# A change to a kernel

A Trainium2 kernel in raw Bass. Each change is traced through the code before it is run; then its result is given, and at the end why.

## The inputs

From the reference program:

~~~python
D_MODEL = 1024
BATCH = 1
SEQ = 256
DEPTH = 2
GRID_W = 64
CTX_LEN = 256
N_BRANCH = 3
GLA_HEADS = 4
GLA_DK = 64
GLA_DV = 128
GLA_GATE_RANK = 16
GLA_GATE_NORM = 16.0
GLA_CHUNK = 64
MLA_HEADS = 8
MLA_Q_LORA = 256
MLA_KV_LORA = 128
MLA_NOPE = 64
MLA_ROPE = 32
MLA_DV = 64
ROPE_THETA = 10000.0
ROPE_FREQS = MLA_ROPE // 4
Q_BLOCK = 128
SC_W = 512
D_FF = 2816
NORM_EPS = 1e-6
IN_SIZES = (GLA_HEADS * GLA_DK, GLA_HEADS * GLA_DK, GLA_HEADS * GLA_DV, GLA_HEADS * GLA_DV,
            2 * GLA_GATE_RANK, MLA_Q_LORA, MLA_KV_LORA, MLA_ROPE, SC_W, SC_W, SC_W,
            N_BRANCH * D_MODEL)
IN_W = sum(IN_SIZES)
kernel_name = 'hybrid_gla_mla_shortconv_dit'
_drawn_inputs = setup_inputs
def setup_inputs(seed: int = 0) -> dict:
    key = jax.random.key(seed)
    ks = iter(jax.random.split(key, 32))
    def nrm(shape, scale):
        return jax.random.normal(next(ks), shape, jnp.float32) * scale
    def gain(shape):
        return 1.0 + nrm(shape, 0.05)
    L = DEPTH
    D = D_MODEL
    return {
        'x': nrm((BATCH, SEQ, D), 1.0),
        'c': nrm((BATCH, D), 1.0),
        'ctx': nrm((BATCH, CTX_LEN, D), 1.0),
        'c_ctx': nrm((D,), 1.0),
        'w_ada': nrm((L, D, 6 * D), 0.5 * D ** -0.5),
        'b_ada': nrm((L, 6 * D), 0.02),
        'norm1_g': gain((L, D)),
        'w_in': nrm((L, D, IN_W), D ** -0.5),
        'w_gk2': nrm((L, 2, GLA_GATE_RANK, GLA_HEADS * GLA_DK), GLA_GATE_RANK ** -0.5),
        'b_gk2': nrm((L, 2, GLA_HEADS * GLA_DK), 0.1),
        'gla_norm_g': gain((L, GLA_HEADS * GLA_DV)),
        'mla_q_norm_g': gain((L, MLA_Q_LORA)),
        'w_uq': nrm((L, MLA_Q_LORA, MLA_HEADS * (MLA_NOPE + MLA_ROPE)), MLA_Q_LORA ** -0.5),
        'mla_kv_norm_g': gain((L, MLA_KV_LORA)),
        'w_ukv': nrm((L, MLA_KV_LORA, MLA_HEADS * (MLA_NOPE + MLA_DV)), MLA_KV_LORA ** -0.5),
        'sc_w': nrm((L, 3, SC_W), 3 ** -0.5),
        'w_br_a': nrm((L, GLA_HEADS * GLA_DV, D), (GLA_HEADS * GLA_DV) ** -0.5),
        'w_br_b': nrm((L, MLA_HEADS * MLA_DV, D), (MLA_HEADS * MLA_DV) ** -0.5),
        'w_br_c': nrm((L, SC_W, D), SC_W ** -0.5),
        'w_o': nrm((L, D, D), D ** -0.5),
        'norm2_g': gain((L, D)),
        'w_ffn_gate': nrm((L, D, D_FF), D ** -0.5),
        'w_ffn_up': nrm((L, D, D_FF), D ** -0.5),
        'ffn_conv_w': nrm((L, 3, D_FF), 3 ** -0.5),
        'ffn_conv_b': nrm((L, D_FF), 0.02),
        'w_ffn_down': nrm((L, D_FF, D), D_FF ** -0.5),
        'final_norm_g': gain((D,)),
    }
def setup_inputs(seed=0):
    import zlib
    import numpy as np
    out = dict(_drawn_inputs(seed))
    spreads = {}
    factors = {'b_gk2': 8.0,
     'gla_norm_g': 7.49,
     'mla_q_norm_g': 8.0,
     'mla_kv_norm_g': 8.0,
     'ffn_conv_b': 8.0}
    for name, (base, spread) in spreads.items():
        noise = np.random.default_rng([zlib.crc32(name.encode()), seed]).standard_normal(out[name].shape)
        drawn = base * np.exp(spread * noise) if base else spread * noise
        out[name] = __import__('jax').numpy.asarray(drawn.astype(out[name].dtype))
    for name, factor in factors.items():
        out[name] = (out[name] * factor).astype(out[name].dtype)
    return out
~~~

## The kernel

This version passes the check below. Parts that the changes do not touch are left out, as marked.

~~~python
from contextlib import ExitStack
import numpy as np
import concourse.bass as bass
from concourse import mybir
F32 = mybir.dt.float32
F32R = mybir.dt.float32r
ALU = mybir.AluOpType
ACT = mybir.ActivationFunctionType
AX_X = mybir.AxisListType.X
P = 128
D = 1024
KD = D // P
C = 256
T = 2 * C
L = 2
GRID_W = 64
EPS = 1e-6
GH, DK, DV, RANK, CHUNK = 4, 64, 128, 16, 64
NCH = T // CHUNK
GATE_NORM = 16.0
MH, NOPE, ROPE, MDV = 8, 64, 32, 64
QK = NOPE + ROPE
QLORA, KVLORA = 256, 128
SCW = 512
FF = 2816
KF = FF // P
FF_PARTS = [8, 8, 6]
SLOTS = 4
AHEAD = 2
MERGED_EARLY = 4
ADA_SLOTS = 4
ADA_CHUNK = 512
ADA_TURNS = 6 * D // ADA_CHUNK
ADA_FIRST = 4
O_Q, O_K, O_V, O_R, O_LR = 0, 256, 512, 1024, 1536
O_CQ = O_LR + 2 * RANK
O_CKV = O_CQ + QLORA
O_KR = O_CKV + KVLORA
O_SB = O_KR + ROPE
O_SC, O_SX = O_SB + SCW, O_SB + 2 * SCW
O_G = O_SX + SCW
BR_A, BR_B, BR_C = 0, 1, 2
V_ADA, V_N1, V_N2, V_GN, V_QN, V_KN, V_SC, V_GK = 0, 48, 56, 64, 68, 70, 71, 83
VA = 87
V_FW, V_FB = 0, 3 * KF
VB = 4 * KF
VC_FIN, VC_CTX, VC_LAT = 0, 8, 16
VC = 24
SH1, SC1, G1, SH2, SC2, G2 = (8 * m for m in range(6))
K_ID, K_MF, K_MB, K_SCAN, K_ROPE = 0, 128, 192, 256, 768
K_ALL = 1024
PROJ = [(8, 1)] * 3 + [(8, 7)] + [(8, 1)] * 12
PROJ_COLUMNS = [O_CQ, O_CQ + P, O_CKV, None] + [o + j * P for j in range(SCW // P) for o in (O_SC, O_SX, O_SB)]
EARLY = 3
MLA_BODY = [(7, 7), (8, 1), (7, 7), (8, 1)]
HEAD_PANELS = [(8, 1), (8, 1), (8, 1), (4, 1), (8, 1), (4, 1)]
GLA = ([(8, 1)] * 2 + HEAD_PANELS * 2) * 2
GATE_BODY = [(8, 1), (4, 1)] * 2
UP_BODY = [(8, 1)] * 4
VEC_DMAS = 9 + 2 + 3
def down_body(part):
    return [(FF_PARTS[part], 1)] * 4
class Panel:
    def __init__(self, slot, turn, loaded, nk, dmas):
        self.slot, self.turn, self.loaded, self.nk, self.dmas = slot, turn, loaded, nk, dmas
class Stream:
    def __init__(self):
        self.turns, self.loaded, self.at = [0] * SLOTS, [0] * SLOTS, 0
    def take(self, kinds):
        out = []
        for nk, dmas in kinds:
            s = self.at % SLOTS
            self.loaded[s] += 16 * dmas
            out.append(Panel(s, self.turns[s], self.loaded[s], nk, dmas))
            self.turns[s] += 1
            self.at += 1
        return out
    def peek(self, kinds):
        keep = list(self.turns), list(self.loaded), self.at
        out = self.take(kinds)
        self.turns, self.loaded, self.at = keep
        return out
    def body(self, i, kinds):
        assert self.at % SLOTS == 0 and len(kinds) == SLOTS
        return [Panel(s, i + self.turns[s], i * (16 * d) + (self.loaded[s] + 16 * d), nk, d)
                for s, (nk, d) in enumerate(kinds)]
    def skip(self, n, kinds):
        for _ in range(n):
            self.take(kinds)
class Steps:
    def __init__(self, eng, sem):
        self.eng, self.sem, self.base, self.n = eng, sem, 0, 0
    def link(self, ins):
        self.mark(ins)
        self.wait()
    def mark(self, ins):
        ins.then_inc(self.sem, 1)
        self.n += 1
    def wait(self, back=0):
        self.eng.wait_ge(self.sem, self.base + (self.n - back))
    def enter(self, i, per):
        self.kept, self.per, self.base = self.n, per, i * per
    def leave(self, turns):
        assert self.n - self.kept == self.per, self.n - self.kept
        self.base, self.n = 0, self.kept + self.per * turns
def build(nc, x, c, ctx, c_ctx, w_ada, b_ada, norm1_g, w_in, w_gk2, b_gk2, gla_norm_g, mla_q_norm_g,
# ... lines 107 to 109 left out
    with ExitStack() as stack:
        def sb(name, shape, dt=F32):
            return stack.enter_context(nc.sbuf_tensor(name, shape, dt))
        def sem(name):
            return stack.enter_context(nc.semaphore(name))
        def sems(name, n):
            return [sem(f"{name}{i}") for i in range(n)]
        bank = [stack.enter_context(nc.psum_tensor(f"bank{i}", [P, 512], F32)) for i in range(8)]
# ... lines 118 to 120 left out
        X = sb("X", [P, KD, T])
        hhi = sb("hhi", [P, KD, T], F32R)
        hlo = sb("hlo", [P, KD, T], F32R)
        M = sb("M", [P, KD, T])
# ... lines 125 to 128 left out
        TA = sb("TA", [P, 2, T])
        TB = sb("TB", [P, 2, T])
        gL = sb("gL", [P, T])
        R = sb("R", [P, T])
        K = sb("K", [P, K_ALL])
# ... lines 134 to 143 left out
        Z = sb("Z", [P, 7680])
# ... lines 145 to 147 left out
        def zv(at, *shape):
            n = int(np.prod(shape))
            v = Z[:, at:at + n]
            if len(shape) == 2:
                v = v.rearrange("p (a b) -> p a b", a=shape[0])
            if len(shape) == 3:
                v = v.rearrange("p (a b c) -> p a b c", a=shape[0], b=shape[1])
            return v
        LR = Z[0:2 * RANK, 0:T]
# ... lines 157 to 174 left out
        Pl = zv(z0 + 3584, 2, T)
        Tc = zv(z0 + 4608, 2, C)
        Tl = zv(z0 + 5120, 4, C)
        OF = zv(z0 + 6144, T)
        mx = zv(z0 + 6656, 4, 4)
# ... lines 180 to 236 left out
        def event(name, context_layer, last_layer=None):
            per_layer[name] = context_layer
            return sem(name)
# ... lines 240 to 259 left out
        exped = event("exped", 4 * MH)
        p_ready = event("p_ready", 4 * MH)
        p_turned = event("p_turned", 3 * MH)
# ... lines 263 to 289 left out
        def at(name, l, value):
            return value + per_layer[name] * l
        def ada_units(l, n):
            if l == 0 and n >= 0:
                return [(ADA_FIRST + n // 2, k) for k in range(4 * (n % 2), 4 * (n % 2) + 4)]
            return [(2 * ADA_TURNS - 1, n - 8)] if l > 0 and n >= 8 else []
        def ada_ends(l, n):
            return next((turn for turn, k in ada_units(l, n) if k == KD - 1), None)
        def chunk_of(turn):
            return turn // ADA_TURNS, turn % ADA_TURNS
        def ada_tiles(k, stage):
            if stage == "first":
                return ahi[:, k, :], alo[:, k, :]
            if stage == "projection":
                return ahi[:, 4 + k % 4, :], alo[:, 4 + k % 4, :]
            return chi[:, k % 3, :], clo[:, k % 3, :]
        def ada_before(k, stage):
            if stage == "first":
                return KD
            if stage == "projection":
                return 4
            return 3 if k >= 3 else 2 if k < 2 else 5
        block = stack.enter_context(nc.Block())
        def q0(l):
            return 0 if l < L - 1 else C
        def streams(l):
            return [0, 1] if l < L - 1 else [1]
        def cols(st):
            return slice(C * st, C * st + C)
        def seg(ap, l):
            return ap.rearrange("p (s n) -> p s n", n=C)[:, q0(l) // C:, :]
        def flat(ap):
            return ap.rearrange("p a n -> p (a n)")
        def scan_order(back):
            if not back:
                return list(range(NCH))
            h = NCH // 2
            return list(range(h - 1, -1, -1)) + list(range(NCH - 1, h - 1, -1))
        def parts(l):
            return [(sum(FF_PARTS[:n]), FF_PARTS[n]) for n in range(len(FF_PARTS))]
# ... lines 330 to 332 left out
            def slot_of(p):
                if not (isinstance(p.turn, int) and p.turn == 0):
                    sp.wait_ge(lo_ready[p.slot], p.turn)
                return raw[:, p.slot]
            def load(p, src):
                sp.dma_start(slot_of(p)[:, 0:p.nk, :], src.rearrange("(k p) n -> p k n", p=P)) \
                    .then_inc(raw_loaded[p.slot], 16)
            def load_ada(l, chunk, k, turn):
                slot = k % ADA_SLOTS
                sp.wait_ge(ada_lo, turn * KD + (k - ADA_SLOTS + 1))
                sp.dma_start(adaw[:, slot, :],
                             w_ada[l, k * P:(k + 1) * P, bass.ds(chunk * ADA_CHUNK, ADA_CHUNK)]) \
                    .then_inc(ada_loaded[slot], 16)
            def swapped(dst, src, sem_):
                for half in range(2):
                    for axis in range(2):
                        to, fro = axis * 16 + half * 8, axis * 16 + (1 - half) * 8
                        sp.dma_start(dst[:, :, to:to + 8], src[:, :, fro:fro + 8]).then_inc(sem_, 16)
# ... lines 351 to 353 left out
            def load_w2(l):
                if l == 0:
                    sp.wait_ge(w2_zero, 1)
                else:
                    sp.wait_ge(z_done, at("z_done", l, 0))
                for way in range(2):
                    sp.dma_start(W2[way * RANK:(way + 1) * RANK, :, way * DK:(way + 1) * DK],
                                 w_gk2[l, way].rearrange("r (h k) -> r h k", h=GH)).then_inc(w2_in, 16)
# ... lines 362 to 455 left out
        def _(pe):
            st = Stream()
            ident = K[:, K_ID:K_ID + P]
            def weights(p):
                pe.wait_ge(lo_ready[p.slot], p.turn + 1)
            def bank_of(p):
                if not (isinstance(p.turn, int) and p.turn == 0):
                    pe.wait_ge(bank_free[p.slot], p.turn)
                return bank[p.slot]
            def mm3(dst, p, ks, rhi, rlo, before=None):
                for n, k in enumerate(ks):
                    if before is not None:
                        before(n)
                    hi, lo = whi[:, p.slot, k, :], wlo[:, p.slot, k, :]
                    pe.matmul(dst, hi, rlo(n), start=(n == 0), stop=False)
                    pe.matmul(dst, hi, rhi(n), start=False, stop=False)
                    last = pe.matmul(dst, lo, rhi(n), start=False, stop=(n == len(ks) - 1))
                return last
            def project(p, first, before=None):
                weights(p)
                mm3(bank_of(p)[:, first:T], p, range(KD), lambda k: hhi[:, k, first:T],
                    lambda k: hlo[:, k, first:T], before).then_inc(panel_done[p.slot], 1)
# ... lines 478 to 492 left out
            def branch(p, tile0, first):
                weights(p)
                mm3(bank_of(p)[:, first:T], p, range(4), lambda k: ahi[:, tile0 + k, first:T],
                    lambda k: alo[:, tile0 + k, first:T]).then_inc(panel_done[p.slot], 1)
            def ada_unit(k, turn, stage):
                if k == 0:
                    if not (isinstance(turn, int) and turn == 0):
                        pe.wait_ge(ada_row, turn)
                pe.wait_ge(ada_lo, turn * KD + (k + 1))
                hi, lo = ada_tiles(k, stage)
                pe.matmul(bank[7][0:4, :], csr[:, k, :], hi, start=(k == 0), stop=False)
                pe.matmul(bank[7][0:4, :], csr[:, k, :], lo, start=False, stop=(k == KD - 1)) \
                    .then_inc(ada_used, 1)
            def ada_wait(turn):
                pe.wait_ge(ada_row, turn + 1)
                if not (isinstance(turn, int) and turn == 0):
                    pe.wait_ge(ada_mod, turn)
            def ada_turn(turn):
                for m in range(4):
                    last = pe.transpose(bank[6][:, 4 * m:4 * m + 4], adarow[:, m * P:(m + 1) * P],
                                        ident[0:4, 0:4])
                last.then_inc(ada_cols, 1)
            def norm_stat(m, first):
                pe.wait_ge(sum_ready, m)
                pe.matmul(bank[4][:, first:T], ones[:, :], M[:, 0, first:T], start=True, stop=True) \
                    .then_inc(stat_ready, 1)
            pe.wait_ge(consts_in, 16)
            pe.wait_ge(vecs_in, 16 * VEC_DMAS)
            for n, rows in enumerate(vec_rows):
                last = pe.transpose(bank[5][:, n * 96:n * 96 + rows], vec_in[n][0:rows, :],
                                    ident[0:rows, 0:rows])
            last.then_inc(start_t, 1)
            pe.wait_ge(tokens_in, 32)
            tok = flat(M[:, :, :]).rearrange("p (t d) -> p t d", t=4)
            for k in range(KD):
                if k >= 4:
                    pe.wait_ge(x_ready[k % 2], k // 2 - 1)
                for t in range(4):
                    last = pe.transpose(bank[k % 4][:, t * P:(t + 1) * P], tok[:, t, k * P:(k + 1) * P],
                                        ident)
                last.then_inc(start_t, 1)
            pe.wait_ge(c_lo_ready, 1)
# ... lines 535 to 544 left out
            for l in range(L):
# ... lines 546 to 548 left out
                ps = st.take(PROJ)
                for n, p in enumerate(ps):
                    if n == 0:
                        project_pair(ps[0:2], first, 2 * l)
# ... lines 553 to 563 left out
                    turn = ada_ends(l, 1 if n == 2 else n)
                    if turn is not None and n > 1:
                        ada_wait(turn)
                        ada_turn(turn)
                    if n == 1:
                        for m in (0, 1):
                            for turn, k in ada_units(l, m):
                                ada_unit(k, turn, "projection")
                pe.wait_ge(c_lo, at("c_lo", l, 3))
                nt = 4 if l == 0 else 2
                nb = 3 if l == 0 else 2
                with pe.Fori(0, MH // 2) as i:
                    ps = st.body(i, MLA_BODY)
                    def heads(e):
                        return i * 2 + (e + 1)
                    def project_head(e):
                        p = ps[2 * e]
                        weights(p)
                        mm3(bank[4][:, first:T], p, (4, 5), lambda k: chi[:, k, first:T],
                            lambda k: clo[:, k, first:T]).then_inc(a_q, 1)
                        mm3(bank[5][:, :], p, (6,), lambda k: chi[:, 2, :], lambda k: clo[:, 2, :]) \
                            .then_inc(a_kv, 1)
                    def score(e):
                        pe.wait_ge(kr_dve, at("kr_dve", l, 1))
                        pe.wait_ge(k_act, heads(e) + at("k_act", l, 0))
                        pe.wait_ge(q_act, heads(e) + at("q_act", l, 0))
                        pe.wait_ge(q_dve, heads(e) + at("q_dve", l, 0))
                        if e == 0:
                            pe.wait_ge(cat_hi, i + at("cat_hi", l, 4))
                        else:
                            pe.wait_ge(o_act, i * 2 + at("o_act", l, 1))
                        for t in range(2):
                            pe.matmul(bank[4 + t][:, :], Qb[0:QK, e, C + t * P:C + (t + 1) * P], Kb[0:QK, e, :],
                                      start=True, stop=True).then_inc(scored, 1)
                        if l == 0:
                            for t in range(2):
                                pe.matmul(bank[7][:, t * C:(t + 1) * C], Qb[0:QK, e, t * P:(t + 1) * P],
                                          Kb[0:QK, e, 0:C], start=True, stop=True).then_inc(scored, 1)
                        for t in range(4):
                            last = pe.transpose(bank[6][:, t * MDV:(t + 1) * MDV], vT[MDV:2 * MDV, t * P:(t + 1) * P],
                                                ident[MDV:2 * MDV, MDV:2 * MDV])
                        last.then_inc(v_turned, 1)
                    def values(e):
                        pe.wait_ge(p_ready, heads(e) * nt + at("p_ready", l, 0))
                        for k in range(4):
                            for t in range(2):
                                at_ = (k % 2) * C + t * P
                                last = pe.transpose(bank[4 + k // 2][:, at_:at_ + P],
                                                    Pl[:, t, k * P:(k + 1) * P], ident)
                            if k % 2:
                                last.then_inc(p_turned, 1)
                        if l == 0:
                            for k in range(2):
                                for t in range(2):
                                    last = pe.transpose(bank[7][:, k * C + t * P:k * C + (t + 1) * P],
                                                        Pc[:, t, k * P:(k + 1) * P], ident)
                            last.then_inc(p_turned, 1)
                        pe.wait_ge(v_act, heads(e) + at("v_act", l, 0))
                        pe.wait_ge(pt_act, i * (2 * (nb - 1)) + (at("pt_act", l, 0) + e * (nb - 1) + 1))
                        for k in range(4):
                            if k == 2:
                                pe.wait_ge(pt_dve, heads(e) + at("pt_dve", l, 0))
                            last = pe.matmul(bank[6][0:MDV, C:T], Vm[:, e, k, :], Tl[:, k, :],
                                             start=(k == 0), stop=(k == 3))
                        if l == 0:
                            pe.wait_ge(pt_act, heads(e) * 2 + at("pt_act", l, 0))
                            for k in range(2):
                                last = pe.matmul(bank[6][0:MDV, 0:C], Vm[:, e, k, :], Tc[:, k, :],
                                                 start=(k == 0), stop=(k == 1))
                        last.then_inc(o_done, 1)
                    for e in range(2):
                        project_head(e)
                        pe.wait_ge(cat_lo, at("cat_lo", l, 4))
                        branch(ps[2 * e], 0, first)
                        score(e)
                        project(ps[2 * e + 1], first)
                        values(e)
                st.skip(MH // 2, MLA_BODY)
                pe.wait_ge(w2_in, 32 * (l + 1))
                ps = iter(st.take(GLA))
                chunks = range(first // CHUNK, NCH)
                def decay_logits(h):
                    pe.matmul(bank[4][:, :], W2[:, h, :], LR, start=True, stop=True).then_inc(z_done, 1)
                def output_stat(h):
                    pe.wait_ge(go_sq, at("go_sq", l, h + 1))
                    pe.matmul(bank[7][:, first:T], ones[:, :], gvT[:, first:T], start=True, stop=True) \
                        .then_inc(g_stat, 1)
                pe.wait_ge(pt_act, at("pt_act", l, (nb - 1) * MH))
                decay_logits(0)
                for h in range(GH):
                    e = h % 2
                    if e == 0:
# ... lines 656 to 666 left out
                    for t in range(4):
                        last = pe.transpose(bank[5][:, t * P:(t + 1) * P], gvT[:, t * P:(t + 1) * P], ident)
                    last.then_inc(g_turned, 1)
                    pe.wait_ge(kst_ready, at("kst_ready", l, h + 1))
                    if h > 0:
                        pe.wait_ge(go_norm, at("go_norm", l, h))
                    for t in range(4):
                        last = pe.transpose(bank[6][:, t * P:(t + 1) * P], gst[:, t * P:(t + 1) * P], ident)
                    last.then_inc(g_turned, 1)
                    for n in chunks:
                        for way in range(2):
                            r = slice(way * DK, (way + 1) * DK)
                            o = slice((n % 2) * CHUNK, (n % 2 + 1) * CHUNK)
                            at_ = (n // 2) * CHUNK
                            tk = slice(n * CHUNK, (n + 1) * CHUNK)
                            last = pe.matmul(bank[7 if way else 4][o, at_:at_ + CHUNK], gk[r, e, tk], gq[r, e, tk],
                                             start=True, stop=True)
                    last.then_inc(ga_done, 1)
# ... lines 685 to 709 left out
                with pe.Fori(0, KD // 2) as i:
                    for n, p in enumerate(st.body(i, GATE_BODY)):
                        if n % 2 == 0:
                            project(p, first)
# ... lines 714 to 717 left out
                with pe.Fori(0, KD // SLOTS) as i:
                    for n, p in enumerate(st.body(i, UP_BODY)):
                        project(p, first, (lambda k: pe.wait_ge(m_lo, 8 * l + k + 1)) if n == 0 else None)
                st.skip(KD // SLOTS, UP_BODY)
                norm_stat(2 * l + 1, first)
                for n, (off, tiles) in enumerate(parts(l)):
                    def hidden(i, stream_arrives):
                        turn = i + (ADA_TURNS + off // 2)
                        ps = st.body(i, UP_BODY)
                        def units(ks):
                            if l == 0:
                                for k in ks:
                                    ada_unit(k, turn, "FFN")
# ... lines 731 to 747 left out
                        else:
                            project(ps[3], first, lambda k: ada_wait(turn) if l == 0 and k == 4 else None)
                        if l == 0:
                            ada_turn(turn)
# ... lines 752 to 756 left out
                    with pe.Fori(0, KD // SLOTS) as i:
                        for m, p in enumerate(st.body(i, down_body(n))):
                            weights(p)
                            before = (lambda k: pe.wait_ge(f_lo, at("f_lo", l, off + k + 1))) if m == 0 else None
# ... lines 761 to 772 left out
        def _(act):
            st = Stream()
            steps = Steps(act, act_step)
            def split(p):
                act.wait_ge(raw_loaded[p.slot], p.loaded)
                if not (isinstance(p.turn, int) and p.turn == 0):
                    act.wait_ge(panel_done[p.slot], p.turn)
                act.activation(whi[:, p.slot, 0:p.nk, :], raw[:, p.slot, 0:p.nk, :], ACT.Copy) \
                    .then_inc(hi_ready[p.slot], 1)
            def full(p):
                act.wait_ge(panel_done[p.slot], p.turn + 1)
                return bank[p.slot]
            def emptied(p):
                act.wait_ge(bank_free[p.slot], p.turn + 1)
            def gate(p, e, first):
                act.activation(TB[:, e, first:T], full(p)[:, first:T], ACT.Tanh, scale=0.5) \
                    .then_inc(bank_free[p.slot], 1)
            def ada_out(turn):
                act.wait_ge(ada_used, (turn + 1) * KD)
                if not (isinstance(turn, int) and turn == 0):
                    act.wait_ge(ada_cols, turn)
                act.activation(adarow, bank[7][0:4, :], ACT.Copy).then_inc(ada_row, 1)
            def ada_split(k, turn, stage):
                if stage == "first":
                    n = 2 * turn + k // 4
                    if k % 4 == 0:
                        act.wait_ge(ada_first[n % 3], 16 * (n // 3 + 1))
                    src = ada_half[n % 3][:, k % 4, :]
                else:
                    act.wait_ge(ada_loaded[k % ADA_SLOTS], (turn - ADA_FIRST) * 32 + 16 * (k // 4 + 1))
                    src = adaw[:, k % ADA_SLOTS, :]
                if stage != "first" or turn > 0:
                    act.wait_ge(ada_used, turn * KD + (k + 1 - ada_before(k, stage)))
                act.activation(ada_tiles(k, stage)[0], src, ACT.Copy).then_inc(ada_hi, 1)
            def inverse_root(dst, src, n):
                steps.link(act.activation(dst, src, ACT.Ln, scale=1.0 / n, bias=eps[:, :]))
                return act.activation(dst, dst, ACT.Exp, scale=-0.5)
            def square(k, first):
                act.activation(M[:, k, first:T], X[:, k, first:T], ACT.Square).then_inc(sq_ready, 1)
            def root(m, first):
                if m > 0:
                    act.wait_ge(ln_ahead, m)
                act.activation(ln_out[:, :], ones[:, 0:1], ACT.Ln).then_inc(ln_ahead, 1)
                act.wait_ge(stat_ready, m + 1)
                inverse_root(R[:, first:T], bank[4][:, first:T], D).then_inc(rms_ready, 1)
            def norm(m, l, w, first):
                act.wait_ge(coef, 2 * l + w + 1)
                for k in range(KD):
                    act.wait_ge(t_ready, 8 * m + k + 1)
                    for s_ in range(first // C, 2):
                        last = act.activation(hhi[:, k, cols(s_)], M[:, k, cols(s_)], ACT.Identity,
                                              scale=am[:, l, w, k, s_:s_ + 1],
                                              bias=mod[:, l, (SH2 if w else SH1) + k, s_:s_ + 1])
                    last.then_inc(hf_hi, 1)
            act.dma_start(K[:, :], consts).then_inc(consts_in, 16)
            n = 0
            for rows, src in ((VC_CTX, c_ctx), (VC_LAT, c[0]), (VC_FIN, final_norm_g)):
                act.dma_start(vec_in[4][rows:rows + KD, :], src.rearrange("(a b) -> a b", b=P)) \
                    .then_inc(vecs_in, 16)
                n += 1
            def both(at_, rows, count):
                return flat(TB[:, :, :])[rows:rows + count, at_ * P:(at_ + L) * P] \
                    .rearrange("p (l n) -> p l n", l=L)
            for at_, rows, src in ((0, V_ADA, b_ada), (0, V_N1, norm1_g), (0, V_N2, norm2_g), (0, V_GN, gla_norm_g),
# ... lines 837 to 839 left out
                count = src.shape[1] // P
                act.dma_start(both(at_, rows, count), src.rearrange("l (a b) -> a l b", b=P)).then_inc(vecs_in, 16)
                n += 1
            for way in range(2):
# ... lines 844 to 867 left out
            for l in range(L):
# ... lines 869 to 927 left out
                def body(i, ps, after):
                    def heads(e):
                        return i * 2 + (e + 1)
                    def project_out(e):
                        act.wait_ge(a_q, heads(e) + at("a_q", l, 0))
                        if l == 0:
                            act.activation(Qb[0:QK, e, 0:C], bank[4][0:QK, 0:C], ACT.Copy)
                        act.activation(Qb[0:NOPE, e, C:T], bank[4][0:NOPE, C:T], ACT.Copy).then_inc(q_act, 1)
                        act.wait_ge(a_kv, heads(e) + at("a_kv", l, 0))
                        act.activation(Kb[0:NOPE, e, :], bank[5][0:NOPE, :], ACT.Copy)
                        act.activation(vT[NOPE:P, :], bank[5][NOPE:P, :], ACT.Copy).then_inc(k_act, 1)
                    def softmax(e):
                        act.wait_ge(v_turned, heads(e) + at("v_turned", l, 0))
                        act.activation(Vm[:, e, :, :], bank[6][:, 0:4 * MDV].rearrange("p (t n) -> p t n", t=4),
                                       ACT.Copy).then_inc(v_act, 1)
                        act.wait_ge(max_ready, heads(e) + at("max_ready", l, 0))
                        for t in range(nt):
                            src = bank[4 + t][:, :] if t < 2 else bank[7][:, (t - 2) * C:(t - 1) * C]
                            dst = Pl[:, t, :] if t < 2 else Pc[:, t - 2, :]
                            act.activation(dst, src, ACT.Exp, bias=mx[:, 1, t:t + 1], scale=scale,
                                           accum_out=mx[:, 2, t:t + 1]).then_inc(exped, 1)
                    def values_out(e):
                        nb = 3 if l == 0 else 2
                        act.wait_ge(p_turned, i * (2 * nb) + (at("p_turned", l, 0) + e * nb + 1))
                        act.activation(Tl[:, 0:2, :], bank[4][:, :].rearrange("p (k n) -> p k n", k=2), ACT.Copy) \
                            .then_inc(pt_act, 1)
                        if l == 0:
                            act.wait_ge(p_turned, i * (2 * nb) + (at("p_turned", l, 0) + e * nb + 3))
                            act.activation(Tc[:, :, :], bank[7][:, :].rearrange("p (k n) -> p k n", k=2), ACT.Copy) \
                                .then_inc(pt_act, 1)
                        act.wait_ge(bank_free[2 * e], ps[2 * e].turn)
                        gate(ps[2 * e + 1], e, first)
                        act.wait_ge(o_done, heads(e) + at("o_done", l, 0))
                        act.activation(OF[e * MDV:(e + 1) * MDV, first:T], bank[6][0:MDV, first:T], ACT.Copy) \
                            .then_inc(o_act, 1)
                    for e in range(2):
                        project_out(e)
                        split((ps + after)[2 * e + 2])
                        softmax(e)
                        split((ps + after)[2 * e + 3])
                        values_out(e)
                    act.wait_ge(o_act, i * 2 + (at("o_act", l, 2)))
                    act.activation(flat(ahi[:, bass.ds(i + 4, 1), first:T]), OF[:, first:T], ACT.Copy) \
                        .then_inc(cat_hi, 1)
# ... lines 972 to 981 left out
                def exp_z(h):
                    act.wait_ge(z_done, at("z_done", l, h + 1))
                    bias = va[:, l, V_GK + h:V_GK + h + 1]
                    steps.link(act.activation(gL[:, :], bank[4][:, :], ACT.Abs, bias=bias))
                    act.activation(gL[:, :], gL[:, :], ACT.Exp, scale=-1.0).then_inc(z_exp, 1)
                def ln_z(h):
                    act.wait_ge(z_exp, at("z_exp", l, h + 1))
                    act.activation(gL[:, :], gL[:, :], ACT.Ln, bias=1.0).then_inc(z_ln, 1)
                def output_rms(h):
                    act.wait_ge(g_stat, at("g_stat", l, h + 1))
                    inverse_root(R[:, first:T], bank[7][:, first:T], DV).then_inc(g_rms, 1)
                def output_hi(h):
                    act.wait_ge(go_norm, at("go_norm", l, h + 1))
                    act.activation(ahi[:, h, first:T], gE[:, first:T], ACT.Copy, scale=0.5).then_inc(cat_hi, 1)
# ... lines 996 to 1055 left out
                def gates(i, ps, after):
                    for e in range(2):
                        split((ps + after)[2 * e + 2])
                        if e == 0:
                            act.wait_ge(bank_free[1], ps[1].turn)
                        else:
                            act.wait_ge(bank_free[3], ps[3].turn)
                        gate(ps[2 * e], e, first)
                        split((ps + after)[2 * e + 3])
# ... lines 1065 to 1095 left out
                        def units(ks):
                            if l == 0:
                                for k in ks:
                                    ada_split(k, i + (ADA_TURNS + off // 2), "FFN")
# ... lines 1100 to 1144 left out
            def ada_split(k, turn, stage):
                pool.wait_ge(ada_hi, turn * KD + (k + 1))
                hi, lo = ada_tiles(k, stage)
                pool.tensor_tensor(lo, adaw[:, k % ADA_SLOTS, :], hi.bitcast(F32), ALU.subtract) \
                    .then_inc(ada_lo, 1)
            def norm(l, w):
                m, first = 2 * l + w, q0(l) if w else 0
                pool.wait_ge(coef, m + 1)
                for k in range(KD):
                    pool.wait_ge(t_ready, 8 * m + k + 1)
                    for s_ in range(first // C, 2):
                        sh = (SH2 if w else SH1) + k
                        last = pool.tensor_scalar(hf[:, k, cols(s_)], M[:, k, cols(s_)],
                                                  am[:, l, w, k, s_:s_ + 1], mod[:, l, sh, s_:s_ + 1],
                                                  ALU.mult, ALU.add)
                    last.then_inc(hf_full, 1)
# ... lines 1161 to 1178 left out
        def _(dve):
            st = Stream()
            steps = Steps(dve, dve_step)
            def split(p):
                dve.wait_ge(hi_ready[p.slot], p.turn + 1)
                dve.tensor_tensor(wlo[:, p.slot, 0:p.nk, :], raw[:, p.slot, 0:p.nk, :],
                                  whi[:, p.slot, 0:p.nk, :].bitcast(F32), ALU.subtract) \
                    .then_inc(lo_ready[p.slot], 1)
            def full(p):
                dve.wait_ge(panel_done[p.slot], p.turn + 1)
                return bank[p.slot]
            def add_square(m, k, first):
                dve.wait_ge(sq_ready, 8 * m + k + 1)
                add = dve.tensor_tensor(M[:, 0, first:T], M[:, 0, first:T], M[:, k, first:T], ALU.add)
                if k < KD - 1:
                    steps.link(add)
                else:
                    add.then_inc(sum_ready, 1)
# ... lines 1197 to 1214 left out
            def ada_in(l, chunk, turn):
                dve.wait_ge(ada_cols, turn + 1)
                b = va[:, l, bass.ds(chunk * 4 + V_ADA, 4)] if not isinstance(chunk, int) else \
                    va[:, l, V_ADA + 4 * chunk:V_ADA + 4 * chunk + 4]
                dst = mod[:, l, bass.ds(chunk * 4, 4), :] if not isinstance(chunk, int) else \
                    mod[:, l, 4 * chunk:4 * chunk + 4, :]
                src = bank[6][:, 0:16].rearrange("p (m s) -> p m s", s=4)
                dve.tensor_tensor(dst, src[:, :, 0:2], b.unsqueeze(2).to_broadcast([P, 4, 2]), ALU.add) \
                    .then_inc(ada_sum, 1)
                dve.wait_ge(ada_sum, turn + 1)
                dve.tensor_tensor(dst, dst, src[:, :, 2:4], ALU.add).then_inc(ada_mod, 1)
            def coefficients(l, w, turns):
                dve.wait_ge(ada_mod, turns)
                sc, g = (SC2, V_N2) if w else (SC1, V_N1)
                dve.scalar_tensor_tensor(out=am[:, l, w, :, :], in0=mod[:, l, sc:sc + KD, :], scalar=1.0,
                                         in1=va[:, l, g:g + KD].unsqueeze(2).to_broadcast([P, KD, 2]),
                                         op0=ALU.add, op1=ALU.mult).then_inc(coef, 1)
            def merge(p, e, j, first, begin):
                src = full(p)[:, first:T]
                dst = flat(M[:, bass.ds(j, 1), first:T]) if not isinstance(j, int) else M[:, j, first:T]
                if begin:
                    dve.scalar_tensor_tensor(out=dst, in0=TB[:, e, first:T], scalar=1.0, in1=src,
                                             op0=ALU.add, op1=ALU.mult).then_inc(bank_free[p.slot], 1)
                    return
                dve.scalar_tensor_tensor(out=TA[:, e, first:T], in0=TB[:, e, first:T], scalar=1.0, in1=src,
                                         op0=ALU.add, op1=ALU.mult).then_inc(bank_free[p.slot], 1)
                dve.wait_ge(bank_free[p.slot], p.turn + 1)
                steps.link(dve.tensor_tensor(dst, dst, TA[:, e, first:T], ALU.add))
            def residual(p, l, j, g):
                first_s = 0 if l < L - 1 else 1
                for s_ in range(first_s, 2):
                    dst = flat(X[:, bass.ds(j, 1), cols(s_)])
                    last = dve.scalar_tensor_tensor(
                        out=dst, in0=full(p)[:, cols(s_)], scalar=mod[:, l, bass.ds(j + g, 1), s_:s_ + 1]
                        .rearrange("p a b -> p (a b)"), in1=dst, op0=ALU.mult, op1=ALU.add)
                last.then_inc(bank_free[p.slot], 1)
# ... lines 1251 to 1253 left out
            for turn in range(ADA_FIRST):
                for k in range(KD):
# ... lines 1256 to 1258 left out
                    dve.tensor_tensor(lo, ada_half[n % 3][:, k % 4, :], hi.bitcast(F32), ALU.subtract) \
                        .then_inc(ada_lo, 1)
                    if k == 3 and turn > 0:
                        ada_in(0, turn - 1, turn - 1)
                    if k == 3 and turn == 0:
                        dve.wait_ge(c_hi_ready, 1)
                        dve.tensor_tensor(csr[:, :, 2:4], cs[:, :, :], csr[:, :, 0:2].bitcast(F32), ALU.subtract) \
# ... lines 1266 to 1278 left out
            for l in range(L):
# ... lines 1280 to 1283 left out
                split(ahead[AHEAD])
                for n, p in enumerate(ps):
                    if n == 0:
                        split(ahead[AHEAD + 1])
                    if n > 1:
                        split(ahead[n + AHEAD])
                    if n == 3:
                        src = full(p)
                        dve.wait_ge(kr_act, at("kr_act", l, 1))
                        dve.tensor_tensor(TA[NOPE:QK, 0, C:T], src[QK:P, C:T], K[QK:P, K_ROPE:K_ROPE + C],
                                          ALU.mult)
                        steps.link(dve.tensor_tensor(kr[NOPE:QK, C:T], src[NOPE:QK, C:T],
                                                     K[NOPE:QK, K_ROPE:K_ROPE + C], ALU.mult))
                        dve.tensor_tensor(kr[NOPE:QK, C:T], kr[NOPE:QK, C:T], TA[NOPE:QK, 0, C:T], ALU.add) \
                            .then_inc(bank_free[p.slot], 1)
                    elif n > 3:
# ... lines 1300 to 1302 left out
                        elif what == 1:
# ... lines 1304 to 1307 left out
                            u, y = seg(cu[:, j % 2, :], l), seg(cy[:, j % 2, :], l)
                            steps.link(dve.scalar_tensor_tensor(
                                out=y[:, :, 1:C], in0=u[:, :, 0:C - 1], scalar=va[:, l, V_SC + j:V_SC + j + 1],
                                in1=y[:, :, 1:C], op0=ALU.mult, op1=ALU.add))
                            steps.link(dve.scalar_tensor_tensor(
                                out=y[:, :, 0:C - 1], in0=u[:, :, 1:C],
                                scalar=va[:, l, V_SC + 8 + j:V_SC + 9 + j], in1=y[:, :, 0:C - 1],
# ... lines 1315 to 1331 left out
                    if 8 <= n <= 10:
                        f = 0 if n == 10 else first
                        dve.wait_ge(c_hi, at("c_hi", l, n - 7))
                        dve.tensor_tensor(clo[:, n - 8, f:T], cf[:, n - 8, f:T],
                                          chi[:, n - 8, f:T].bitcast(F32), ALU.subtract).then_inc(c_lo, 1)
                    if ada_ends(l, n - 1) is not None:
                        ada_in(*chunk_of(ada_ends(l, n - 1)), ada_ends(l, n - 1))
                turn = ada_ends(l, len(ps) - 1)
                ada_in(*chunk_of(turn), turn)
                if l == 0:
                    coefficients(0, 1, ADA_TURNS)
                dve.wait_ge(bank_free[3], ps[3].turn + 1)
                for e in range(2):
                    last = dve.tensor_copy(Kb[NOPE:QK, e, :], kr[NOPE:QK, :])
                last.then_inc(kr_dve, 1)
                nt = 4 if l == 0 else 2
                nb = 3 if l == 0 else 2
                def body(i, ps, after):
                    def heads(e):
                        return i * 2 + (e + 1)
                    def rotate(e):
                        dve.wait_ge(a_q, heads(e) + at("a_q", l, 0))
                        dve.wait_ge(q_act, heads(e) + at("q_act", l, 0))
                        dve.tensor_tensor(TA[NOPE:QK, 0, C:T], bank[4][QK:P, C:T], K[QK:P, K_ROPE:K_ROPE + C],
                                          ALU.mult)
                        steps.link(dve.tensor_tensor(Qb[NOPE:QK, e, C:T], bank[4][NOPE:QK, C:T],
                                                     K[NOPE:QK, K_ROPE:K_ROPE + C], ALU.mult))
                        dve.tensor_tensor(Qb[NOPE:QK, e, C:T], Qb[NOPE:QK, e, C:T], TA[NOPE:QK, 0, C:T],
                                          ALU.add).then_inc(q_dve, 1)
                    def softmax(e):
                        for t in range(nt):
                            if t < 3:
                                tiles = t + 1 if t < 2 else nt
                                dve.wait_ge(scored, i * (2 * nt) + (at("scored", l, 0) + e * nt + tiles))
                            src = bank[4 + t][:, :] if t < 2 else bank[7][:, (t - 2) * C:(t - 1) * C]
                            last = dve.reduce_max(mx[:, 0, t:t + 1], src, AX_X)
                        steps.link(last)
                        dve.tensor_scalar(mx[:, 1, 0:nt], mx[:, 0, 0:nt], -scale, None, ALU.mult) \
                            .then_inc(max_ready, 1)
                        dve.wait_ge(exped, i * (2 * nt) + (at("exped", l, 0) + (e + 1) * nt))
                        steps.link(dve.reciprocal(mx[:, 3, 0:nt], mx[:, 2, 0:nt]))
                        for t in range(nt):
                            pr = Pl[:, t, :] if t < 2 else Pc[:, t - 2, :]
                            dve.tensor_scalar(pr, pr, mx[:, 3, t:t + 1], None, ALU.mult).then_inc(p_ready, 1)
                    def values_out(e):
                        dve.wait_ge(p_turned, i * (2 * nb) + (at("p_turned", l, 0) + e * nb + 2))
                        if e == 1:
                            dve.wait_ge(o_done, i * 2 + at("o_done", l, 1))
                        dve.tensor_copy(Tl[:, 2:4, :], bank[5][:, :].rearrange("p (k n) -> p k n", k=2)) \
                            .then_inc(pt_dve, 1)
                    for e in range(2):
                        rotate(e)
                        split((ps + after)[2 * e + 2])
                        softmax(e)
                        values_out(e)
                        dve.wait_ge(bank_free[2 * e + 1], ps[2 * e + 1].turn + 1)
                        merge(ps[2 * e], e, i * 2 + e, first, True)
                        split((ps + after)[2 * e + 3])
                    dve.wait_ge(cat_hi, i + (at("cat_hi", l, 4) + 1))
                    dve.tensor_tensor(flat(alo[:, bass.ds(i + 4, 1), first:T]), OF[:, first:T],
                                      flat(ahi[:, bass.ds(i + 4, 1), first:T]).bitcast(F32),
                                      ALU.subtract).then_inc(cat_lo, 1)
                turns, links = MH // 2, 6
                with dve.Fori(0, turns - 1) as i:
                    steps.enter(i, links)
                    body(i, st.body(i, MLA_BODY), st.body(i + 1, MLA_BODY))
                steps.leave(turns - 1)
                last_body = st.body(turns - 1, MLA_BODY)
                st.skip(turns, MLA_BODY)
                body(turns - 1, last_body, st.peek(GLA))
                ps = st.take(GLA)
                ahead = ps + st.peek(GATE_BODY)[0:AHEAD]
                n = 0
                dve.wait_ge(cat_lo, at("cat_lo", l, 8))
                for half in range(2):
                    r, o = slice(half * CHUNK, (half + 1) * CHUNK), slice((1 - half) * CHUNK, (2 - half) * CHUNK)
                    dve.memset(gA[r, :, o], 0.0)
                dve.memset(gS[0:DK, 0, :], 0.0)
                steps.link(dve.memset(gS[DK:P, NCH // 2 - 1, :], 0.0))
                chunk_pairs = slice(first // P, T // P)
                pairs = (T - first) // P
                def log_decay(h):
                    dve.wait_ge(z_done, at("z_done", l, h + 1))
                    dve.wait_ge(z_ln, at("z_ln", l, h + 1))
                    if h > 0:
                        dve.wait_ge(g_turned, at("g_turned", l, 2 * h))
                    steps.link(dve.tensor_scalar(gx[:, :], bank[4][:, :], va[:, l, V_GK + h:V_GK + h + 1], 0.0,
                                                 ALU.add, ALU.min))
                    steps.link(dve.tensor_tensor(gx[:, :], gx[:, :], gL[:, :], ALU.subtract))
                    dve.tensor_tensor_scan(gst[0:DK, :], K[0:DK, K_SCAN:K_SCAN + T], gx[0:DK, :], 0.0,
                                           ALU.mult, ALU.add)
                    dve.tensor_tensor_scan(gst[DK:P, ::-1], K[DK:P, K_SCAN:K_SCAN + T][:, ::-1],
                                           gx[DK:P, ::-1], 0.0, ALU.mult, ALU.add).then_inc(b_ready, 1)
                def output_norm(h):
                    dve.wait_ge(g_rms, at("g_rms", l, h + 1))
                    steps.link(dve.scalar_tensor_tensor(
                        out=gE[:, first:T], in0=bank[6][:, first:T], scalar=va[:, l, V_GN + h:V_GN + h + 1],
                        in1=R[:, first:T], op0=ALU.mult, op1=ALU.mult))
                    dve.tensor_tensor(gE[:, first:T], gE[:, first:T], gr[:, first:T], ALU.mult) \
                        .then_inc(go_norm, 1)
                def output_lo(h):
                    dve.wait_ge(cat_hi, at("cat_hi", l, 8 + h + 1))
                    dve.scalar_tensor_tensor(out=alo[:, h, first:T], in0=gE[:, first:T], scalar=0.5,
                                             in1=ahi[:, h, first:T].bitcast(F32), op0=ALU.mult,
                                             op1=ALU.subtract).then_inc(cat_lo, 1)
                log_decay(0)
                for h in range(GH):
# ... lines 1439 to 1461 left out
                    dve.tensor_tensor(gk[:, e, :], gk[:, e, :], gx[:, :], ALU.mult).then_inc(k_decayed, 1)
                    steps.mark(dve.tensor_tensor(gq[:, e, first:T], gq[:, e, first:T], gE[:, first:T], ALU.mult))
                    dve.wait_ge(k_decayed, at("k_decayed", l, h + 1))
                    for way in range(2):
# ... lines 1466 to 1476 left out
                    for way, mask in ((0, K_MF), (1, K_MB)):
                        src = bank[7 if way else 4][:, 0:C].rearrange("p (n i) -> p n i", i=CHUNK)
                        last = dve.tensor_tensor(
                            TA[:, way, 0:C].rearrange("p (n i) -> p n i", i=CHUNK)[:, chunk_pairs, :],
                            src[:, chunk_pairs, :],
                            K[:, mask:mask + CHUNK].unsqueeze(1).to_broadcast([P, pairs, CHUNK]), ALU.mult)
                    steps.link(last)
                    for half in range(2):
                        r = slice(half * CHUNK, (half + 1) * CHUNK)
# ... lines 1486 to 1499 left out
                    for m in range(NCH - 1):
# ... lines 1501 to 1508 left out
                        if m < NCH - 2:
                            steps.link(last)
                    last.then_inc(gs_ready, 1)
                    split(ahead[n + AHEAD])
# ... lines 1513 to 1519 left out
                def merge_lo(k):
                    dve.wait_ge(m_hi, 8 * l + k + 1)
                    dve.scalar_tensor_tensor(out=hlo[:, k, first:T], in0=M[:, k, first:T], scalar=0.5,
                                             in1=hhi[:, k, first:T].bitcast(F32), op0=ALU.mult,
                                             op1=ALU.subtract).then_inc(m_lo, 1)
                def gates(i, ps, after):
                    for e in range(2):
                        split((ps + after)[2 * e + 2])
                        split((ps + after)[2 * e + 3])
                        dve.wait_ge(bank_free[2 * e], ps[2 * e].turn + 1)
                        if e == 1 and isinstance(i, int):
                            for k in range(MERGED_EARLY):
                                merge_lo(k)
# ... lines 1533 to 1637 left out
_INS = ["x", "c", "ctx", "c_ctx", "w_ada", "b_ada", "norm1_g", "w_in", "w_gk2", "b_gk2", "gla_norm_g",
        "mla_q_norm_g", "w_uq", "mla_kv_norm_g", "w_ukv", "sc_w", "w_br_a", "w_br_b", "w_br_c", "w_o",
        "norm2_g", "w_ffn_gate", "w_ffn_up", "ffn_conv_w", "ffn_conv_b", "w_ffn_down", "final_norm_g"]
def kernel(**inputs):
# ... lines 1642 to 1645 left out
    for name in _INS + ["consts"]:
        a = constants() if name == "consts" else np.ascontiguousarray(inputs[name])
        arrays[f"in_{name}"] = a
        args.append(nc.dram_tensor(f"in_{name}", a.shape, F32, kind="ExternalInput").ap())
    args.append(nc.dram_tensor("out_0", (1, C, D), F32, kind="ExternalOutput").ap())
# ... lines 1651 to 1654 left out
~~~

## The check

Each version is built for the chip and then run in the instruction-level simulator with its race detector on. The run must end, and the outputs must be finite and agree with the reference within bounds. A version can fail by a data race, a semaphore race, a deadlock, NaN or inf, wrong values, a read of memory that it has not written, or a refusal by the build. The simulator fills memory that was never written with NaN and refuses most reads of bytes that still belong to an earlier tile. The race detector takes semaphore waits and drains, with what follows from them, as order. Queue order serves between TensorE's matmuls and transposes, except in the row-tile case below; on another engine it does not order a compute instruction's write after an earlier compute instruction's read, whatever the distance. It also counts as data races, when nothing orders them, two engines on one PSUM bank and 32-partition quadrant, reads included; two matmuls from different row tiles of one tiling mode into one bank and quadrant; and two Pool instructions in which different Q7 cores both read or both write the same 16 partitions, the cores being counted from each operand's start partition. A wait on an engine's compute instruction covers its earlier compute instructions. Most reads of SBUF or PSUM bytes last written under another tensor's name are refused, padding included.

## Change 1, to the kernel above

~~~diff
--- before.py
+++ after.py
@@ -604,15 +604,16 @@
                                                 ident[MDV:2 * MDV, MDV:2 * MDV])
                         last.then_inc(v_turned, 1)
                     def values(e):
-                        pe.wait_ge(p_ready, heads(e) * nt + at("p_ready", l, 0))
-                        for k in range(4):
-                            for t in range(2):
+                        for t in range(2):
+                            pe.wait_ge(p_ready, i * (2 * nt) + (at("p_ready", l, 0) + e * nt + t + 1))
+                            for k in range(4):
                                 at_ = (k % 2) * C + t * P
                                 last = pe.transpose(bank[4 + k // 2][:, at_:at_ + P],
                                                     Pl[:, t, k * P:(k + 1) * P], ident)
-                            if k % 2:
-                                last.then_inc(p_turned, 1)
+                                if t and k % 2:
+                                    last.then_inc(p_turned, 1)
                         if l == 0:
+                            pe.wait_ge(p_ready, heads(e) * nt + at("p_ready", l, 0))
                             for k in range(2):
                                 for t in range(2):
                                     last = pe.transpose(bank[7][:, k * C + t * P:k * C + (t + 1) * P],
@@ -1368,9 +1369,9 @@
                         steps.link(last)
                         dve.tensor_scalar(mx[:, 1, 0:nt], mx[:, 0, 0:nt], -scale, None, ALU.mult) \
                             .then_inc(max_ready, 1)
-                        dve.wait_ge(exped, i * (2 * nt) + (at("exped", l, 0) + (e + 1) * nt))
-                        steps.link(dve.reciprocal(mx[:, 3, 0:nt], mx[:, 2, 0:nt]))
                         for t in range(nt):
+                            dve.wait_ge(exped, i * (2 * nt) + (at("exped", l, 0) + e * nt + t + 1))
+                            steps.link(dve.reciprocal(mx[:, 3, t:t + 1], mx[:, 2, t:t + 1]))
                             pr = Pl[:, t, :] if t < 2 else Pc[:, t - 2, :]
                             dve.tensor_scalar(pr, pr, mx[:, 3, t:t + 1], None, ALU.mult).then_inc(p_ready, 1)
                     def values_out(e):
@@ -1391,7 +1392,7 @@
                     dve.tensor_tensor(flat(alo[:, bass.ds(i + 4, 1), first:T]), OF[:, first:T],
                                       flat(ahi[:, bass.ds(i + 4, 1), first:T]).bitcast(F32),
                                       ALU.subtract).then_inc(cat_lo, 1)
-                turns, links = MH // 2, 6
+                turns, links = MH // 2, 2 * (2 + nt)
                 with dve.Fori(0, turns - 1) as i:
                     steps.enter(i, links)
                     body(i, st.body(i, MLA_BODY), st.body(i + 1, MLA_BODY))
~~~

### Trace

Step 1. The hunks in order.
- PE `values(e)`: the loops swap, so `t` is outer and `k` inner. A `p_ready` wait of `e * nt + t + 1` comes before each `t`. `p_turned` is incremented only at `t` = 1 for odd `k`. The old full `p_ready` wait moves under `if l == 0`, before the `Pc` transposes. Touched: banks 4, 5 and 7, `Pl`, `Pc`, `p_ready`, `p_turned`.
- DVE `softmax(e)`: one wait for all `exped` and one reciprocal over `nt` columns become a wait, a linked reciprocal and a scale per `t`. Touched: `mx` rows 2 and 3, `Pl`, `Pc`, `exped`, `dve_step`, `p_ready`.
- DVE `links`: 6 becomes `2 * (2 + nt)`.

Step 2. Does the link count match the new body? Per `e`, `rotate` links once, `softmax` links once after `reduce_max` and then `nt` times at the reciprocals. `values_out` and `split` link nothing, and `merge(..., True)` returns before its link. That is 2 + nt per head: 12 for `l` = 0 (nt = 4) and 8 for `l` = 1 (nt = 2). `2 * (2 + nt)` gives 12 and 8, so the assertion in `leave` holds. `nt` is set above that line. The old value, 2 * 3 = 6, agrees with the same counting.

Step 3. Do the `exped` waits count correctly? ACT increments `exped` once per `t`, in order. For l = 0, i = 0, e = 0, DVE waits for 1, 2, 3, 4; for e = 1, 5 to 8. At i = 1, e = 0, t = 0 it waits for 8 + 0 + 0 + 1 = 9. At i = 3, e = 1, t = 3 it waits for 24 + 4 + 4 = 32, which is 4 * MH. For l = 1 the base is 32, and its last wait is 32 + 12 + 2 + 2 = 48. Only ACT's Exp increments it, so each value has one meaning.

Step 4. Are the `mx` columns safe when handled one at a time? DVE reads `mx[:, 2, t:t+1]` after the Exp that accumulates into that column, while ACT may be writing column t + 1, which is different bytes. The reciprocal writes `mx[:, 3, t:t+1]` and is linked before the scale reads it. The next head's Exp overwrites `mx[:, 2, ...]` only after `max_ready`, which DVE increments after all these linked reciprocals. The shapes are [P, 1] fp32 in SBUF, which VectorE accepts. This place is sound.

Step 5. `p_ready` and `p_turned` values. DVE still increments `p_ready` once per tile. PE waits for 1 and 2 at i = 0, e = 0, then for 4 when l = 0; at i = 3, e = 1 it waits for 24 + 4 + 1 = 29, then 30, then heads(1) * 4 = 32. `p_turned` increments at t = 1, k = 1 and t = 1, k = 3, then once for the context: three per head for l = 0 and two for l = 1, matching `nb`. By the first increment bank 4 has received t = 0 and t = 1 for k = 0, 1; by the second, bank 5 is complete. ACT's `+ 1` wait and DVE's `+ 2` wait for bank 4 and bank 5 therefore still mean what they meant.

Step 6. Do the reordered transposes cover the same places? With k = 0..3, banks are 4, 4, 5, 5 and `at_` is 0 or 256 plus 128 * t. Over both `t` that fills columns 0 to 511 of both banks, each block once. Nothing accumulates, so the order does not alter the result of the transposes themselves.

Step 7. What lay in banks 4 and 5 before, and who still reads it? `score(e)` writes the latent scores into `bank[4 + t]`: query tile 0 in bank 4 and query tile 1 in bank 5. DVE reads both with `reduce_max`. ACT reads both in `act.activation(dst, src, ACT.Exp, ...)`, where `src = bank[4 + t][:, :]` for t < 2. The new PE loop writes, already at t = 0, `bank[4 + k // 2]` for k = 2 and 3, which is bank 5. Is ACT's Exp of tile 1 finished by then?

Take l = 0, i = 0, e = 0. PE passes `p_ready` >= 1. That increment comes from DVE's scaling of `Pl[:, 0, :]`. That instruction follows `dve.wait_ge(exped, 1)`, and `exped` = 1 comes from the Exp of t = 0, which reads bank 4. So bank 4 is free of its reader. The Exp of t = 1, reading bank 5 over all 128 partitions, increments `exped` to 2. DVE waits for 2 only in the next turn of its loop, after the instruction that gave `p_ready` = 1. Nothing PE has observed implies `exped` >= 2.

Step 8. Is there another edge from that Exp to PE? Before `values(e)`, PE waited in `score(e)` on `kr_dve`, `k_act`, `q_act`, `q_dve` and `cat_hi` or `o_act`. All of these come from instructions that ACT or DVE issued before this head's softmax. The `v_act` and `pt_act` waits stand after the transposes, and `v_act` precedes the Exps on ACT in any case. The removed wait `heads(e) * nt` stood before the first transpose and covered every Exp, because DVE used to wait for all `exped` before scaling anything. Its replacement under `if l == 0` comes after the bank 5 writes. So no edge remains.

The consequence is a PE write of bank 5, columns 0 to 127 (k = 2) and 256 to 383 (k = 3), against ACT's unordered read of the whole bank. The Trainium skill's PSUM page says two engines on one bank and quadrant at once raise a collision, and that a semaphore must guard by bank. Here the very bytes overlap as well, so late Exp reads could take transposed probabilities in place of scores.

Step 9. Does the same hold elsewhere? For e = 1, every i, and l = 1, `p_ready` at t = 0 again covers only the Exp of t = 0, so the gap recurs for every head. Bank 7 is safe: the `Pc` transposes follow the full `p_ready`, which covers the Exps of t = 2 and 3. DVE's `reduce_max` of bank 5 precedes `max_ready`, ahead of `exped`, and is ordered. `Pl[:, 1, :]` is read only after `p_ready` + 2.

Step 10. Weighing. The counts agree, no cycle appears, the operands are legal, and no unwritten bytes are read. The one fault is PE's write into bank 5 at t = 0, k = 2 without order after ACT's Exp of tile 1. It is missing on every schedule, from the first head of layer 0. Wrong values could follow only if the timing overlaps, and they rank behind it. The forecast is that the race detector reports a data race between the transpose and the Exp on bank 5.

Verdict before the run: it fails with a data race (chance of passing: 3 in 100).

### Result

The version failed with a data race.

~~~text
PsumBankConflict: PSUM bank conflict (core 0): PE WRITE(bank5) and the earlier Activation READ(bank5) both use PSUM bank 5, partitions 0-31, and nothing orders them: the earlier instruction is Activation instruction #202 and engine PE is only synchronized with Activation instructions through #201.
Prior Instruction I-7465 : ACT Activation out=[dt.float32@Z_set+4608:[[7680, 128], [1, 512]], dt.float32@Z_set+7177:[[7680, 128], [1, 1]]] in=[dt.float32@bank5_set:[[512, 128], [1, 512]], dt.float32@Z_set+7173:[[7680, 128], [1, 1]], 0.10206207261596575, 0] func=ActivationFunctionType.Exp  update:S[exped]++1
Current Instruction I-2277 :  PE Matmult out=[dt.float32@bank5_set:[[512, 128], [1, 128]]] in=[dt.float32@K_set:[[1024, 128], [1, 128]], dt.float32@Z_set+4352:[[7680, 128], [1, 128]]] start_tensor_calc=True stop_tensor_calc=True is_transpose=True tile_size=(128, 128) tile_position=(0, 0) 
~~~

## Trying a fix

Steps 7 and 8 found this fault: bank 5 in the message is tile 1's score bank, read by Activation instruction #202; PE is synchronized only through #201, the Exp of tile 0. The repair must order the `k` = 2 transpose of tile 0 after the second `exped` increment of the head.

~~~diff
--- before.py
+++ after.py
@@ -608,4 +608,6 @@
                             pe.wait_ge(p_ready, i * (2 * nt) + (at("p_ready", l, 0) + e * nt + t + 1))
                             for k in range(4):
+                                if t == 0 and k == 2:
+                                    pe.wait_ge(exped, i * (2 * nt) + (at("exped", l, 0) + e * nt + 2))
                                 at_ = (k % 2) * C + t * P
                                 last = pe.transpose(bank[4 + k // 2][:, at_:at_ + P],
~~~

PE now enters bank 5 only after the Exp of tile 1, while tile 0's bank 4 transposes still start on one `p_ready`. The count is 2 for the first head, 30 for the last of layer 0 and 48 for the last of layer 1. ACT needs nothing from these transposes to reach that Exp, so no cycle appears. Bank 7 keeps its full wait. The remaining risk is a second fault, hidden by the first, in the per-column DVE work; it looks small. Chance of passing: 92 in 100.

The patched version passed the check.

The run confirms that the wait on `exped` cures the fault and uncovers no other; the patched version was not run on a chip. It gives up only the overlap of tile 0's bank 5 transposes with the Exp of tile 1. The `k` = 0 and 1 transposes may still start after one `p_ready`, and the per-tile softmax stays. `Pc` keeps its full wait, so bank 7 needs no mending.

## Why change 1 failed

The rule is in the message: two engines on one PSUM bank and partition group need an order, reads included. The Trainium skill's PSUM page reports collisions and wrong reads when such accesses overlap, so a chip is exposed. The bytes overlap as well. Whether they meet in time is not run.

Before the change, DVE waited for all `nt` Exps before any scaling, and PE waited for all the head's `p_ready` before its first transpose.

The trace in hindsight. The forecast was right, by the true cause. Step 7 decided it, and step 8 looked for another edge and found none. The passing run of the patched version supports both.

The recounts in steps 2, 3, 5 and 6 hold: 12 and 8 links, `exped` ending at 32 and 48, `p_ready` waits of 29, 30 and 32, and banks 4, 4, 5, 5.

Of the waits before `values(e)`, step 8 lists only those in `score(e)`. It omits those of `project(ps[2 * e + 1], first)`, on `lo_ready` and `bank_free`, which stand between `score` and `values`. They are met by work placed before this head's softmax, so its conclusion stands. The patched version keeps the per-tile DVE softmax and link count, which supports steps 2 to 5.

To carry over. When one wait for all tiles is split into per-tile waits, list every PSUM bank written after each partial wait and check that this wait, or another ordered before the write, covers the other engines' earlier reads and writes of that bank in the same partition group, not only the data being consumed.
